# A change to a kernel

A Trainium2 kernel in Tile for eight cores. Each change is traced through the code before it is run; then its result is given, and at the end why.

## The inputs

From the reference program:

~~~python
D_MODEL = 1024
BATCH = 1
SEQ = 256
DEPTH = 2
N_META = 16
Q_BLOCK = 128
N_BRANCH = 4
BRANCH_WIDTH = 512
A_HEADS = 4
A_HEAD_DIM = 64
A_V_DIM = 2 * A_HEAD_DIM
B_HEADS = 4
B_KEY_DIM = 64
B_VAL_DIM = 128
B_GATE_RANK = 16
B_GATE_TAU = 16.0
B_CHUNK = 64
C_HEADS = 4
C_Q_RANK = 256
C_KV_RANK = 128
C_NOPE_DIM = 128
C_ROPE_DIM = 64
C_V_DIM = 128
ROPE_THETA = 10000.0
D_Q_HEADS = 8
D_KV_HEADS = 2
D_HEAD_DIM = 64
WINDOW = 128
N_BUCKETS = 32
MAX_DISTANCE = 128
N_BIAS_COLS = 2 * A_HEADS + D_Q_HEADS
D_FF = 2816
CONV_WIDTH = 3
NORM_EPS = 1e-6
NEG_INF = -1e30
IN_WIDTHS = (
    A_HEADS * 2 * A_HEAD_DIM,
    A_HEADS * 2 * A_HEAD_DIM,
    A_HEADS * A_V_DIM,
    B_HEADS * B_KEY_DIM,
    B_HEADS * B_KEY_DIM,
    B_HEADS * B_VAL_DIM,
    B_HEADS * B_VAL_DIM,
    2 * B_GATE_RANK,
    C_Q_RANK,
    C_KV_RANK,
    C_ROPE_DIM,
    D_Q_HEADS * D_HEAD_DIM,
    D_KV_HEADS * D_HEAD_DIM,
    D_KV_HEADS * D_HEAD_DIM,
    N_BRANCH * D_MODEL,
)
~~~

The reference program's inputs, by name, type and shape, before any split over the cores:

~~~text
x: bfloat16 [1, 256, 1024]
meta_tokens: bfloat16 [16, 1024]
rel_bias_table: bfloat16 [32, 16]
norm_mix_pre: bfloat16 [2, 1024]
norm_mix_post: bfloat16 [2, 1024]
norm_ffn_pre: bfloat16 [2, 1024]
norm_ffn_post: bfloat16 [2, 1024]
w_in: bfloat16 [2, 1024, 8416]
diff_lambda: bfloat16 [2, 4, 64]
diff_subln: bfloat16 [2, 128]
gla_gate_up: bfloat16 [2, 2, 16, 256]
gla_gate_bias: bfloat16 [2, 2, 256]
gla_norm: bfloat16 [2, 128]
mla_q_norm: bfloat16 [2, 256]
mla_w_q_up: bfloat16 [2, 256, 768]
mla_kv_norm: bfloat16 [2, 128]
mla_w_kv_up: bfloat16 [2, 128, 1024]
swa_sinks: bfloat16 [2, 8]
w_branch: bfloat16 [2, 4, 512, 1024]
w_out: bfloat16 [2, 1024, 1024]
ffn_w_up: bfloat16 [2, 1024, 5632]
ffn_conv_w: bfloat16 [2, 3, 5632]
ffn_conv_b: bfloat16 [2, 5632]
ffn_w_down: bfloat16 [2, 2816, 1024]
~~~

## The kernel

This version passes the check below. Parts that the changes do not touch are left out, as marked.

~~~python
import math
from contextlib import nullcontext
import ml_dtypes
import numpy as np
from concourse import mybir
import concourse.bass as bass
A = mybir.ActivationFunctionType
O = mybir.AluOpType
AX = mybir.AxisListType
BF = mybir.dt.bfloat16
F32 = mybir.dt.float32
ALL = [list(range(8))]
T = 272
EPS = 1e-6
NEG = -1e30
CAP = math.exp(44.0)
LNEXP = "natural_log_exp_and_others"
SYNC = mybir.DependencyInfo(mybir.DependencyClass.Sync, mybir.DependencyReason.DATA)
GELU = "gelu_apprx_tanh_and_others"
KCH = [(0, 128), (128, 128), (256, 16)]
QCH = [(0, 128), (128, 128), (240, 32)]
FCH = [(0, 128), (128, 128), (256, 96)]
def input_shard_spec():
    return {}
def _bucket(rel):
    half, max_exact = 16, 8
    ret = np.where(rel > 0, half, 0)
    n = np.abs(rel)
    nf = np.maximum(n, 1).astype(np.float32)
    large = max_exact + (
        np.log(nf / np.float32(max_exact)) / np.float32(math.log(128 / max_exact)) * np.float32(half - max_exact)
    ).astype(np.int32)
    large = np.minimum(large, half - 1)
    return ret + np.where(n < max_exact, n, large)
def _onehots():
    out = np.zeros((33, 544), np.float32)
    for j in range(543):
        rel = j - 271
        out[int(_bucket(np.array(rel))), j] = 1.0
        if abs(rel) > 128:
            out[32, j] = 1.0
    return out
def _rope_table():
    inv = 10000.0 ** (-np.arange(32, dtype=np.float32) / 32)
    ang = np.arange(T, dtype=np.float32)[None, :] * inv[:, None]
    c, s = np.cos(ang), np.sin(ang)
    return np.concatenate([c, c, c, c, -s, s, -s, s], 0).astype(np.float32).reshape(2, 128, T)
def _const_mats():
    ident = np.eye(128, dtype=np.float32)
    anti = ident[::-1]
    sel = np.zeros((128, 4, 34), np.float32)
    sel[0:34, 0] = np.eye(34)
    sel[16:34, 1, 16:34] = np.eye(18)
    sel[0:16, 3, 0:16] = np.eye(16)
    return np.concatenate([ident, anti, sel.reshape(128, 136)], 1).astype(ml_dtypes.bfloat16)
R_NORM = {"norm_mix_pre": 0, "norm_mix_post": 16, "norm_ffn_pre": 32, "norm_ffn_post": 48}
R_QN, R_KVN, R_SUB, R_GLA = 64, 68, 70, 72
SHARE = {
# ... lines 59 to 62 left out
def cw_row(l, j):
    return l * 3 + j if j < 3 else 6 + l
def kernel(tc, ins, outs):
    nc = tc.nc
    V, S, G, PE = nc.vector, nc.scalar, nc.gpsimd, nc.tensor
    pid = nc.partition_id()
    with (
        tc.sbuf_pool(name="const", bufs=1) as kp,
        tc.sbuf_pool(name="wts", bufs=1) as wp,
        tc.sbuf_pool(name="act", bufs=1) as ap_,
        tc.psum_pool(name="ps", bufs=1) as pp,
    ):
        _Kernel(tc, ins, outs, nc, V, S, G, PE, pid, kp, wp, ap_, pp).run()
class _Kernel:
    def __init__(self, tc, ins, outs, nc, V, S, G, PE, pid, kp, wp, sp, pp):
        self.__dict__.update(locals())
        self.t1 = pid < 4
    def mm(self, shape=(128, T), dt=F32):
        return self.pp.tile(list(shape), dt, name="mm", tag="mm", bufs=4)
    def w2(self):
        return self.pp.tile([128, 2, 512], F32, name="w2", tag="w2", bufs=2)
    def st(self, name, shape, dt=BF):
        return self.sp.tile(list(shape), dt, name=name, tag=SHARE.get(name, name))
    def open_window(self, after=None):
        self.gate_inst = self.arrival if after is None else after.name
    def ld_after(self, out, in_, **kw):
        d = self.ld(out, in_, **kw)
        if self.gate_inst is not None:
            self.tc.add_manual_dep(d.ins, self.gate_inst, SYNC)
        return d
    def table(self, name):
        self.tc.keep_in_program_order(self.S.preload_act_table_set(name))
    def ld(self, out, in_, eng=None, **kw):
        return (eng or self.nc.sync).dma_start(out=out, in_=in_, **kw)
    def warm(self, p, n):
        for _ in range(n):
            self.PE.matmul(p, lhsT=self.ones[:, 0:128], rhs=self.ones[:], start=True, stop=True)
    def group(self, lhs, rhs, m=128, n=8, out=None, warm=0):
        p = self.mm((m, T)) if out is None else out
        self.warm(p if out is not None else p[:], warm)
        for c in range(n):
            self.PE.matmul(p if out is not None else p[:], lhsT=lhs(c), rhs=rhs(c), start=(c == 0), stop=(c == n - 1))
        return p
    def constants(self):
        nc, kp = self.nc, self.kp
        V, G, PE, S = self.V, self.G, self.PE, self.S
        ins, pid = self.ins, self.pid
        act = nc.scalar
        rows = kp.tile([128, 128], BF, name="rows")
        V.memset(rows[:], 0.0)
        mats = kp.tile([128, 392], BF, name="mats")
        self.ld(mats[:], nc.inline_tensor(_const_mats(), name="cmats")[:, :], eng=act)
        chunks = lambda t: t[:, :].rearrange("l (c p) -> (l c) p", p=128)
        self.ld(rows[0:16, :], chunks(ins["norm_mix_pre"]), eng=act)
        self.raw = kp.tile([32, 16], BF, name="tabraw")
        self.ld(self.raw[:], ins["rel_bias_table"][:, :], eng=act)
        self.oh = kp.tile([33, 544], BF, name="oh")
        self.ld(self.oh[:], nc.inline_tensor(_onehots().astype(ml_dtypes.bfloat16), name="onehots")[:, :], eng=act)
        hrow = kp.tile([34, 1024], BF, name="hrow")
# ... lines 122 to 127 left out
        mrow = kp.tile([16, 1024], BF, name="mrow")
# ... lines 129 to 131 left out
        self.ones = kp.tile([128, T], BF, name="ones")
        V.memset(self.ones[:], 1.0)
        self.twos = kp.tile([128, 128], BF, name="twos")
        V.memset(self.twos[:], 2.0)
        self.eps = kp.tile([128, 1], F32, name="eps")
        V.memset(self.eps[:], EPS)
        pt = self.mm((128, 128), BF)
        PE.transpose(pt[:, 0:16], rows[0:16, :], self.ident[0:16, 0:16])
        self.vec = kp.tile([128, 128], F32, name="vec")
        V.tensor_copy(self.vec[:, 0:16], pt[:, 0:16])
        ph = self.mm((128, 8, 34))
        sel = mats[:, 256:392]
        for c in range(8):
            PE.matmul(
                ph[:, c, :], lhsT=hrow[:, 128 * c : 128 * c + 128], rhs=sel[0:34, bass.ds(first * 34, 34)],
                start=(c == 0), stop=False,
            )
            PE.matmul(
                ph[:, c, :], lhsT=mrow[:, 128 * c : 128 * c + 128], rhs=sel[0:16, bass.ds(first * 34 + 68, 34)],
                start=False, stop=(c == 7),
            )
        self.h = kp.tile([128, 8, 34], F32, name="h")
        V.tensor_copy(self.h[:], ph[:])
    def early_loads(self):
        nc, kp, ins, pid = self.nc, self.kp, self.ins, self.pid
        chunks = lambda t: t[:, :].rearrange("l (c p) -> (l c) p", p=128)
        rows = self.rows2 = kp.tile([10, 128], BF, name="rows2")
        self.ld(rows[8:10, :], ins["gla_norm"][:, :], eng=nc.gpsimd)
# ... lines 160 to 162 left out
        lamb = self.lamb = kp.tile([128, 2, 2, 2, 64], BF, name="lamb")
# ... lines 164 to 168 left out
        self.rope_own = kp.tile([64, 2, 34], F32, name="rope_own")
        self.ld(self.rope_own[:], rt[:, 0:64, bass.ds(pid * 34, 34)].rearrange("s p t -> p s t"))
        self.rowg = kp.tile([2, 2, 64], BF, name="rowg")
        self.ld(self.rowg[:], ins["gla_gate_bias"][:, :, bass.ds((pid % 4) * 64, 64)])
        self.rows3 = kp.tile([64, 128], BF, name="rows3")
        self.V.memset(self.rows3[:], 0.0)
        self.skall = kp.tile([128, 2, 16], BF, name="skall")
# ... lines 176 to 178 left out
    def bias_values(self):
        nc, kp = self.nc, self.kp
        V, G, PE, S = self.V, self.G, self.PE, self.S
        ins, pid = self.ins, self.pid
        oh, raw = self.oh, self.raw
        tab = kp.tile([33, 8, 2, 2], BF, name="tab")
# ... lines 185 to 189 left out
        mine = kp.tile([33, 4], BF, name="tabmine")
        V.tensor_copy(mine[:], tab[:].rearrange("b c s o -> b (c s o)")[:, bass.ds(pid * 4, 4)])
        tv = kp.tile([4, 544], BF, name="tv")
        for s in range(2):
            p = self.mm((4, 272))
            PE.matmul(p[:], lhsT=mine[:], rhs=oh[:, 272 * s : 272 * s + 272], start=True, stop=True)
            V.tensor_copy(tv[:, 272 * s : 272 * s + 272], p[:])
        self.scr = scr = nc.dram_tensor("biasvals", [4, 544], BF)
        self.ld(scr[:, :], tv[:])
    def bias_tables(self):
        nc, kp = self.nc, self.kp
        V, G, PE, S = self.V, self.G, self.PE, self.S
        ins, pid = self.ins, self.pid
        scr, skall = self.scr, self.skall
        pr = self.mm((128, 10), BF)
        PE.transpose(pr[:], self.rows2[:], self.ident[0:10, 0:10])
        V.tensor_copy(self.vec[:, R_QN : R_QN + 10], pr[:])
        self.lgain = kp.tile([128, 2, 3], F32, name="lgain")
        V.tensor_copy(self.lgain[:, :, 0:2], pr[:, 0:4].rearrange("p (l c) -> p l c", c=2))
        V.tensor_copy(self.lgain[:, :, 2], pr[:, 4:6])
        pt = self.mm((128, 2), BF)
        PE.transpose(pt[:], self.rowg[:].rearrange("l d n -> l (d n)"), self.ident[0:2, 0:2])
        self.gb = kp.tile([128, 2], F32, name="gb")
        V.tensor_copy(self.gb[:], pt[:])
        sk = kp.tile([128, 2, 2], BF, name="skb")
        V.tensor_copy(sk[:], skall[:, :, bass.ds(pid * 2, 2)])
        self.sink = kp.tile([128, 2, 5], F32, name="sink")
# ... lines 217 to 220 left out
        self.nsink = kp.tile([128, 2, 5], F32, name="nsink")
        V.tensor_scalar(self.nsink[:], self.sink[:], -1.0, None, O.mult)
        self.sel3 = kp.tile([64, 16], BF, name="sel3")
        for b in range(2):
# ... lines 225 to 227 left out
        self.Bs = bs = kp.tile([128, 2, 3, T], BF, name="bs")
        def toep(out, row, off, dims):
            b = scr[row, off : off + 1]
            self.ld(out, bass.AP(b.tensor, b.offset, dims), eng=nc.scalar)
# ... lines 232 to 236 left out
    def late_constants(self):
        nc, kp = self.nc, self.kp
        V, G, PE, S = self.V, self.G, self.PE, self.S
        ins, pid = self.ins, self.pid
        self.msk = kp.tile([128, 3, T + 128], BF, name="msk")
        G.memset(self.msk[:], 0.125)
        def select(t, w, cm):
            G.affine_select(
                out=t, in_=t, pattern=[[-cm, w]], compare_op=O.is_ge, fill=0.0, base=0, channel_multiplier=cm
            )
        for i, (k0, n) in enumerate(KCH):
            select(self.msk[0:n, i, k0 : k0 + n], n, 1)
            select(self.msk[0:n, i, T : T + n], n, -1)
        pr = kp.tile([128, 2, 2, 64], F32, name="lampr")
        V.tensor_tensor(pr[:], self.lamb[:, :, :, 0, :], self.lamb[:, :, :, 1, :], O.mult)
        ls = kp.tile([128, 2, 2], F32, name="lams")
        V.tensor_reduce(ls[:], pr[:], AX.X, O.add)
        S.activation(ls[:], ls[:], A.Exp)
        self.nlam = kp.tile([128, 2], F32, name="nlam")
        V.tensor_tensor(self.nlam[:], ls[:, :, 1], ls[:, :, 0], O.subtract)
        self.gsub = kp.tile([128, 2], F32, name="gsub")
        self.lam5 = kp.tile([128, 2, 5], F32, name="lam5")
        V.memset(self.lam5[:], 1.0)
        for l in range(2):
            li = 0.8 - 0.6 * math.exp(-0.3 * l)
            V.tensor_scalar(self.nlam[:, l : l + 1], self.nlam[:, l : l + 1], -li, None, O.add)
            V.tensor_copy(self.lam5[:, l, 2:4], self.nlam[:, l : l + 1].broadcast_to([128, 2]))
            V.tensor_copy(self.lam5[32:64, l, 4:5], self.nlam[32:64, l : l + 1])
            V.tensor_scalar(self.gsub[:, l : l + 1], self.vec[:, R_SUB + l : R_SUB + l + 1], 1.0 - li, None, O.mult)
    def late_rows(self):
        nc, kp = self.nc, self.kp
        ins, pid = self.ins, self.pid
# ... lines 269 to 272 left out
        self.rowsb = rows = kp.tile([8, 2, 352], BF, name="rowsb")
# ... lines 274 to 279 left out
    def conv_constants(self):
        nc, kp = self.nc, self.kp
        V, G, PE, S = self.V, self.G, self.PE, self.S
        ins, pid = self.ins, self.pid
        rows = self.rowsb
        pt = self.mm((128, 64), BF)
        PE.transpose(pt[:], self.rows3[:], self.ident[0:64, 0:64])
        V.tensor_copy(self.vec[:, 16:64], pt[:, 0:48])
        pt = self.mm((128, 8, 8), BF)
        for gv in range(2):
            for i, (f0, n) in enumerate(FCH):
                PE.transpose(pt[0:n, gv * 3 + i, :], rows[:, gv, f0 : f0 + n], self.ident[0:8, 0:8])
        self.vecb = kp.tile([128, 8, 8], F32, name="vecb")
# ... lines 293 to 295 left out
    def cols(self, l, o, n):
        return self.ins["w_in"][l, :, bass.ds(o, n)].rearrange("(c p) n -> p c n", p=128)
    def weights_lat(self, l, W):
        W["lat"] = self.wp.tile([128, 8, 512], BF, name="w_lat%d" % l)
        self.ld_after(W["lat"][:, :, 0:448], self.cols(l, 3104, 448), eng=self.nc.scalar if l == 0 else None)
    def weights_attn(self, l, W):
        h, k = self.pid % 4, self.pid // 4
        def t(name, n):
            return self.wp.tile([128, 8, n], BF, name="%s%d" % (name, l))
        W["qk0"] = t("w_qk0", 256)
        W["v"] = t("w_v", 192)
        W["bd"] = t("w_bd", 224)
        self.ld_after(W["qk0"][:, :, 0:128], self.cols(l, h * 128 + k * 3552, 128))
        self.ld_after(W["qk0"][:, :, 128:256], self.cols(l, h * 128 + k * 2048 + 512, 128))
    def swap(self, t, a, b):
        self.G.tensor_copy(t[:, :, b : b + 32], t[:, :, a + 32 : a + 64])
        self.G.tensor_copy(t[:, :, b + 32 : b + 64], t[:, :, a : a + 32])
    def weights_attn2(self, l, W):
        wp, ins, pid, ld = self.wp, self.ins, self.pid, self.ld_after
        w = ins["w_in"]
        c2, c1 = pid >= 4, pid < 4
        h = pid % 4
        b, v = W["bd"], W["v"]
        def cols(o, n):
            return w[l, :, bass.ds(o, n)].rearrange("(c p) n -> p c n", p=128)
        ld(b[:, :, 192:224], cols(3072, 32), cond=c2)
        ld(b[:, :, 128:192], cols(h // 2 * 64 + 4064, 64), cond=c2)
        if l == 0:
            self.rope = self.kp.tile([128, 2, T], F32, name="rope")
            ld(self.rope[:], self.rt[:, :, :].rearrange("s p t -> p s t"))
        ld(v[:, :, 0:128], cols(h * 128 + (pid // 4) * 1024 + 1024, 128))
        W["qu"] = wp.tile([128, 2, 384], BF, name="w_qu%d" % l)
# ... lines 328 to 331 left out
        W["kvu"] = wp.tile([128, 256], BF, name="w_kvu", tag="w_kvu")
        ld(W["kvu"][:], ins["mla_w_kv_up"][l, :, bass.ds(h * 256, 256)], cond=c1)
        W["gu"] = wp.tile([96, 128], BF, name="w_gu", tag="w_gu")
# ... lines 335 to 337 left out
    def weights_attn3(self, l, W):
        h, c2 = self.pid % 4, self.pid >= 4
        b, v = W["bd"], W["v"]
        self.ld_after(v[:, :, 128:192], self.cols(l, h // 2 * 64 + 4192, 64), cond=c2)
        self.ld_after(b[:, :, 0:64], self.cols(l, h * 64 + 1536, 64), cond=c2)
        self.ld_after(b[:, :, 64:128], self.cols(l, h * 64 + 1792, 64), cond=c2)
    def prep_qu(self, W):
        self.swap(W["qu"], 128, 256)
        self.swap(W["qu"], 128, 320)
        self.G.tensor_copy(W["qu"][:, :, 192:256], W["qu"][:, :, 128:192])
    def weights_gate(self, l, W, e):
        if e == 0:
            W["gate"] = self.wp.tile([128, 8, 2, 256], BF, name="w_gate", tag="w_gate")
        self.ld_after(
            W["gate"][:, :, e, :],
            self.ins["w_in"][l, :, bass.ds(self.branch(e) * 1024 + self.pid // 2 * 256 + 4320, 256)].rearrange(
                "(c p) n -> p c n", p=128
            ),
        )
    def branch(self, e):
        return (self.pid % 2) * 3 if e == 0 else 2 - self.pid % 2
    def weights_merge(self, l, W):
        W["br"] = self.wp.tile([128, 8, 256], BF, name="w_br", tag="w_br")
        for e in range(2):
            self.ld_after(
                W["br"][:, 4 * e : 4 * e + 4, :],
                self.ins["w_branch"][l, bass.ds(self.branch(e), 1), :, bass.ds(self.pid // 2 * 256, 256)].rearrange(
                    "n (h p) d -> p (n h) d", p=128
                ),
            )
    def weights_rest(self, l, W):
        wp, ins, pid, ld = self.wp, self.ins, self.pid, self.ld_after
        W["out"] = wp.tile([128, 8, 1024], BF, name="w_out", tag="w_out")
        for i in range(2):
            ld(
                W["out"][:, 4 * i : 4 * i + 4, :],
                ins["w_out"][l, 512 * i : 512 * i + 512, :].rearrange("(c p) n -> p c n", p=128),
            )
    def weights_up(self, l, W, gv):
        if gv == 0:
            W["up"] = self.wp.tile([128, 8, 2, 352], BF, name="w_up", tag="w_up")
        self.ld_after(
            W["up"][:, :, gv, :],
            self.ins["ffn_w_up"][l, :, bass.ds(self.pid * 352 + 2816 * gv, 352)].rearrange("(c p) n -> p c n", p=128),
        )
    def weights_down(self, l, W):
        wp, ins, pid, ld = self.wp, self.ins, self.pid, self.ld_after
        W["dn"] = wp.tile([128, 3, 1024], BF, name="w_dn", tag="w_dn")
        ld(W["dn"][:, 0:2, :], ins["ffn_w_down"][l, bass.ds(pid * 352, 256), :].rearrange("(c p) n -> p c n", p=128))
        ld(W["dn"][0:96, 2, :], ins["ffn_w_down"][l, bass.ds(pid * 352 + 256, 96), :])
    def allgather(self, name, src, f):
        o = self.st(name, [128, 8, f])
        with self.tc.collective(replica_groups=ALL, shared_outs=[o[:]], sems=1) as cc:
            (r,) = cc.sems
            inc = cc.remote_dma_broadcast_einops(o[:], src, remote_sem=r, repeat="R p f -> S p R f")
            self.arrival = cc.wait_inc(r, inc, acquire=[o[:]]).ins.name
        return o
    def alltoall(self, name, src, f):
        o = self.st(name, [128, 8, f])
        with self.tc.collective(replica_groups=ALL, shared_outs=[o[:]], sems=1) as cc:
            (r,) = cc.sems
            inc = cc.remote_dma_broadcast_einops(o[:], src, remote_sem=r, rearrange="R p S f -> S p R f")
            self.arrival = cc.wait_inc(r, inc, acquire=[o[:]]).ins.name
        return o
    def rstd(self, name, ss, n, width, rows=128):
        r = self.st(name, [128, width], F32)
        self.S.activation(r[0:rows], ss, A.Ln, bias=self.eps[0:rows], scale=1.0 / n)
        self.S.activation(r[0:rows], r[0:rows], A.Exp, scale=-0.5)
        return r
    def token_rstd(self, name, src):
        sq = self.st("tok_sq", [128, 8, 34])
        self.S.activation(sq[:], src, A.Square)
        ss = self.mm((128, 34))
        for c in range(8):
            self.PE.matmul(ss[:], lhsT=self.ones[:, 0:128], rhs=sq[:, c, :], start=(c == 0), stop=(c == 7))
        return self.rstd(name, ss[:], 1024, 34)
    def gain(self, name, l):
        r = R_NORM[name] + 8 * l
        return self.vec[:, r : r + 8].unsqueeze(2).broadcast_to([128, 8, 34])
    def prenorm_gather(self, gname, l):
        V = self.V
        hg = self.st("hg", [128, 8, 34], F32)
        V.tensor_tensor(hg[:], self.h[:], self.gain(gname, l), O.mult)
        r = self.token_rstd("rs_pre", self.h[:])
        return self.emit_u(hg, r, True)
    def emit_u(self, hg, r, split):
        V = self.V
        rb = r[:].unsqueeze(1).broadcast_to([128, 8, 34])
        u = self.st("u_own", [128, 2, 8, 34])
        self.u_first = V.tensor_tensor(u[:, 0], hg[:], rb, O.mult).ins
        if split:
            V.tensor_tensor(hg[:], hg[:], rb, O.mult)
            self.u_last = V.tensor_tensor(u[:, 1], hg[:], u[:, 0], O.subtract).ins
            self.u_own = u
        return self.allgather("u_all", u[:, 0].rearrange("p c t -> p (c t)"), T)
    def sums(self, dst, sq, start, stop):
        for c in range(8):
            self.PE.matmul(
                dst, lhsT=self.ones[:, 0:128], rhs=sq[:, c, :], start=(start and c == 0), stop=(stop and c == 7)
            )
    def before_residual(self, gname, l):
        self.hg0 = self.st("hg0", [128, 8, 34], F32)
        self.V.tensor_tensor(self.hg0[:], self.h[:], self.gain(gname, l), O.mult)
        self.hsq = self.st("hsq", [128, 8, 34])
        self.S.activation(self.hsq[:], self.h[:], A.Square)
    def residual(self, f, scale, gname, l, next_g, next_l, split=False):
        V, S, G = self.V, self.S, self.G
        sq = self.st("tok_sq", [128, 8, 34])
        S.activation(sq[:], f[:], A.Square, scale=scale)
        s3 = self.mm((128, 2, 34))
        if next_g:
            self.sums(s3[:, 1], self.hsq, True, False)
        self.sums(s3[:, 0], sq, next_g is None, True)
        r = self.rstd("rs_post", s3[:, 0], 1024, 34)
        rb = r[:].unsqueeze(1).broadcast_to([128, 8, 34])
        fg = self.st("fg", [128, 8, 34], F32)
        V.scalar_tensor_tensor(fg[:], f[:], scale, self.gain(gname, l), O.mult, O.mult)
        u = None
        if next_g:
            fh = self.st("fh", [128, 8, 34])
            V.tensor_tensor(fh[:], fg[:], self.h[:], O.mult)
            fsq = self.st("fsq", [128, 8, 34])
            S.activation(fsq[:], fg[:], A.Square)
            s4 = self.mm((128, 2, 34))
            self.sums(s4[:, 0], fh, True, False)
            self.sums(s4[:, 1], fsq, False, True)
            hg = self.st("hg", [128, 8, 34], F32)
            G.tensor_tensor(hg[:], fg[:], self.gain(next_g, next_l), O.mult)
# ... lines 466 to 473 left out
            u = self.emit_u(hg, r2, split)
        with self.tc.issue_after(self.u_first) if next_g else nullcontext():
            V.tensor_tensor(fg[:], fg[:], rb, O.mult)
            V.tensor_tensor(self.h[:], self.h[:], fg[:], O.add)
        return u
    def latents(self, l, W, first, second):
        V, S, PE = self.V, self.S, self.PE
        self.swap(W["lat"], 384, 448)
        L = self.mm((128, 4, 2, 34))
# ... lines 483 to 495 left out
        S.activation(sq[:], lf[:, 0:3, :], A.Square)
        ss = self.mm((128, 3, 34))
        for j in range(2):
            for i in range(2):
                PE.matmul(ss[:, j], lhsT=self.ones[:, 0:128], rhs=sq[:, i], start=(i + j == 0), stop=False)
        PE.matmul(ss[:, 2], lhsT=self.twos[:], rhs=sq[:, 2], start=False, stop=True)
        r = self.st("lat_r", [128, 3, 34], F32)
        S.activation(r[:], ss[:], A.Ln, bias=self.eps[:], scale=1.0 / 256)
        with self.tc.issue_after(S.activation(r[:], r[:], A.Exp, scale=-0.5).ins):
            second(p)
        V.tensor_tensor(lf[:, 0:3], lf[:, 0:3], self.lgain[:, l].unsqueeze(2).broadcast_to([128, 3, 34]), O.mult)
# ... lines 507 to 520 left out
    def scores(self, streams):
        PE = self.PE
        ns = len(streams)
        ws = [self.w2() for _ in streams]
        s3 = self.mm((32 * ns, T))
        dst = lambda si, i: ws[si][:, i, 0:T] if i < 2 else s3[32 * si : 32 * si + 32]
        nt = len(streams[0]["q"])
        for i, (q0, n) in enumerate(QCH):
            for j in range(nt):
                for si, s in enumerate(streams):
                    PE.matmul(
                        dst(si, i), lhsT=s["q"][j][:, q0 : q0 + n], rhs=s["k"][j][:, 0:T],
                        start=(j == 0), stop=(j == nt - 1 and s.get("bias") is None),
                    )
            for si, s in enumerate(streams):
                if s.get("bias") is not None:
                    PE.matmul(
                        dst(si, i), lhsT=self.anti[0:n, 128 - n : 128], rhs=self.Bs[0:n, s["bias"], (1, 0, 2)[i], :],
                        start=False, stop=True,
                    )
        return ws, s3
    def softmax(self, tag, sc, l, scale=1.0, sink=False, mult=None, split=False, diag=None):
        V, S = self.V, self.S
# ... lines 544 to 551 left out
        P = self.st("P" + tag, [128, e + 1, T])
        dg = self.st("dg" + tag, [128, e, 128])
        dg3 = self.st("dh" + tag, [nr, 16])
        def shift(a, b):
            if scale != 1.0:
                V.tensor_scalar(m[:, a:b], m[:, a:b], scale, None, O.mult)
            if sink:
                V.tensor_tensor(m[:, a:b], m[:, a:b], self.nsink[:, l, a:b], O.min)
        def ends(a, b):
            if sink:
                V.tensor_tensor(z[:, a:b], z[:, a:b], es[:, a:b], O.add)
            V.reciprocal(z[:, a:b], z[:, a:b])
            if mult is not None:
                V.tensor_tensor(z[:, a:b], z[:, a:b], mult[:, a:b], O.mult)
        for si in range(ns):
            if split:
                for j in range(2):
                    V.tensor_reduce(
                        m[:, 2 * si + j : 2 * si + j + 1], ws[si][:, j, 0:T], AX.X, O.max, negate=True
                    )
            else:
                V.tensor_reduce(m[:, 2 * si : 2 * si + 2], ws[si][:, :, 0:T], AX.X, O.max, negate=True)
            shift(2 * si, 2 * si + 2)
            if sink and si == ns - 1:
# ... lines 576 to 582 left out
            if si == 0:
                V.tensor_reduce(m[0:nr, e : e + 1], s3[:], AX.X, O.max, negate=True)
                shift(e, e + 1)
        self.exp_last = S.activation(
            P[0:nr, e, :], s3[:], A.Exp, bias=m[0:nr, e : e + 1], scale=scale, accum_out=z[0:nr, e : e + 1]
        ).ins
        def finish():
            if ns > 1:
                ends(0, 2)
            for j in range(e):
                if j == 2 * ns - 2:
                    ends(2 * ns - 2, e + 1)
                (diag or V).tensor_scalar(dg[:, j, :], self.ident, z[:, j : j + 1], None, O.mult)
            self.dg_last = (diag or V).tensor_scalar(dg3[:], self.sel3[0:nr, :], z[0:nr, e : e + 1], None, O.mult).ins
            return P, dg, dg3
        return finish
    def transposed(self, tag, sm, group):
        P, dg, dg3 = sm
        e = P.shape[1] - 1
        a, b = 32 * group[0], 32 * group[-1] + 32
        out = []
        for c, (k0, n) in enumerate(KCH):
            pt = self.mm((n, T))
            for i in range(2):
                for si in group:
                    self.PE.matmul(
                        pt[:, 128 * i : 128 * i + 128], lhsT=P[:, 2 * si + i, k0 : k0 + n], rhs=dg[:, 2 * si + i, :],
                        start=(i == 0 and si == group[0]), stop=False,
                    )
            self.PE.matmul(pt[:, 256:T], lhsT=P[a:b, e, k0 : k0 + n], rhs=dg3[a:b, :], start=False, stop=True)
            t = self.st("T%s%d" % (tag, c), [n, T])
            if c == 1:
                self.V.tensor_copy(t[:], pt[:])
            else:
                self.S.activation(t[:], pt[:], A.Copy)
            out.append(t)
        return out
    def head_norm(self, tag, o, g, width=T):
        sq = self.st("hsq" + tag, [128, T])
        self.S.activation(sq[:], o, A.Square)
        ss = self.mm()
        self.ss_ins = self.PE.matmul(ss[:], lhsT=self.ones[:, 0:128], rhs=sq[:], start=True, stop=True).ins
        return self.rstd("hrs" + tag, ss[:], 128, T)
    def values(self, name, lhs, rhs, nd):
        p = self.mm((128, 3, 128))
        for c, (k0, n) in enumerate(KCH):
            for d in range(nd):
                self.PE.matmul(
                    p[0:n, c, :], lhsT=lhs(d, slice(k0, k0 + n)), rhs=rhs(d), start=(d == 0), stop=(d == nd - 1)
                )
        t = self.st(name, [128, 3, 128])
        with self.tc.issue_after(self.exp_last):
            self.S.activation(t[:, 0:2], p[:, 0:2], A.Copy)
            self.S.activation(t[0:16, 2], p[0:16, 2], A.Copy)
        return [t[0:n, c, :] for c, (k0, n) in enumerate(KCH)]
    def arm_ac(self, l, W, uc, q16, kr, o0, gate):
        V, S, PE = self.V, self.S, self.PE
        self.prep_qu(W)
        A_ = self.scores(
# ... lines 642 to 645 left out
        def qup(o):
            return self.group(lambda i: W["qu"][:, ks[i][0], o : o + 128], lambda i: lt[:, ks[i][1]], n=4)
        def pair(name, p, rows=128, scale=1.0):
            hi, lo = self.st(name + "h", [128, T]), self.st(name + "l", [rows, T])
            S.activation(hi[:], p, A.Copy, scale=scale)
            V.scalar_tensor_tensor(lo[:], p[0:rows], scale, hi[0:rows], O.mult, O.subtract)
            return hi, lo
        smA = self.softmax("A", A_, l, mult=self.lam5[:, l], split=True)
        av = self.values("av", lambda d, k: uc[:, d, k], lambda d: W["v"][:, d, 0:128], 8)
        qp = qup(128)
        qpf = self.st("qpf", [128, T], F32)
# ... lines 657 to 660 left out
        V.tensor_tensor(qpf[:], qpf[:], qsf[:], O.add)
        kn = self.group(lambda i: W["kvu"][:, 0:128], lambda i: lt[:, 2 + 4 * i], n=2)
        knh, knl = pair("kn", kn[:])
        qn = qup(0)
# ... lines 665 to 667 left out
        self.G.tensor_copy(klc[:].rearrange("p (r t) -> p r t", t=34), lt[:, 2])
        kpc = self.st("kpc", [128, T])
        self.G.tensor_copy(kpc[:].rearrange("p (r t) -> p r t", t=34), lt[:, 3])
        smA = smA()
        pt = self.transposed("A", smA, (0, 1))
        C_ = self.scores(
            [{
                "q": [qnh[:], qnl[:], qnh[:], qph[:], qpl[:]],
                "k": [knh[:], knh[:], knl[:], kpc[:], kpc[0:64]],
            }]
        )
        o = self.mm()
        for c, (k0, n) in enumerate(KCH):
            PE.matmul(o[:], lhsT=av[c], rhs=pt[c][:], start=(c == 0), stop=(c == 2))
        r = self.head_norm("A", o[:], None)
        oa = self.st("oA0", [128, T], F32)
        V.tensor_scalar(oa[:], o[:], self.gsub[:, l : l + 1], None, O.mult)
        V.tensor_tensor(o0[:], oa[:], r[:], O.mult)
        smC = self.softmax("C", C_, l, split=True)
        with self.tc.issue_after(self.ss_ins):
            gate(0, True)
            gate(1, True)
        cv = self.values("cv", lambda d, k: klc[:, k], lambda d: W["kvu"][:, 128:256], 1)
        smC = smC()
        return smC, cv
    def tail_c(self, smC, cv, o1, fill):
        pt = self.transposed("C", smC, (0,))
        o = self.mm()
        for c, (k0, n) in enumerate(KCH):
            last = self.PE.matmul(o[:], lhsT=cv[c], rhs=pt[c][:], start=(c == 0), stop=(c == 2)).ins
        self.V.tensor_copy(o1[:], o[:])
        with self.tc.issue_after(last):
            fill(0)
            fill(1)
    def arm_db(self, l, W, us, uc, q16, kr, o0, gate):
        V, S, G, PE = self.V, self.S, self.G, self.PE
        bd = W["bd"]
        twice = lambda p, o: [
            PE.matmul(
                p[64 * d : 64 * d + 64, :], lhsT=bd[:, c, o : o + 64], rhs=us(c), start=(c == 0), stop=(c == 7)
            )
            for c in range(8) for d in range(2)
        ]
        kg = self.group(lambda c: bd[:, c, 128:224], us, m=96)
        dkt = self.st("dkt", [128, T])
        for d in range(2):
            S.activation(dkt[64 * d : 64 * d + 64], kg[0:64], A.Copy)
        glt = self.st("glt", [96, T])
        S.activation(glt[64:96], kg[64:96], A.Copy)
        bv = []
        def bvals(c):
            k0, n = KCH[c]
            p = self.mm((n, 192))
            for d in range(8):
                PE.matmul(p[:], lhsT=uc[:, d, k0 : k0 + n], rhs=W["v"][:, d, :], start=(d == 0), stop=(d == 7))
            t = self.st("bv%d" % c, [n, 192])
            with self.tc.issue_after(self.exp_last):
                S.activation(t[:], p[:], A.Copy)
            bv.append(t)
        la, ab = self.st("la", [128, T], F32), self.st("absx", [128, T], F32)
        pre = self.mm()
        PE.matmul(pre[:], lhsT=W["gu"][64:96], rhs=glt[64:96], start=True, stop=True)
        gb = self.gb[:, l : l + 1]
        S.activation(ab[:], pre[:], A.Abs, bias=gb)
        D_ = self.scores(
            [{"q": [q16[64 * m : 64 * m + 64]], "k": [dkt[64 * m : 64 * m + 64]], "bias": m} for m in range(2)]
        )
        V.tensor_scalar(la[:], pre[:], gb, 0.0, O.add, O.min)
        S.activation(ab[:], ab[:], A.Exp, scale=-1.0)
        S.activation(ab[:], ab[:], A.Ln, bias=1.0)
        smD = self.softmax("D", D_, l, sink=True)
        for c in range(3):
            bvals(c)
        V.tensor_tensor(la[:], la[:], ab[:], O.subtract)
        Bx = self.st("Bx", [128, T], F32)
        V.tensor_tensor_scan(Bx[:], self.onesf[:], la[:], 0.0, O.mult, O.add)
        V.tensor_tensor(Bx[64:128], la[64:128], Bx[64:128], O.subtract)
        smD = smD()
        bqk = self.w2()
        bq, bk = bqk[:, 0, 0:T], bqk[:, 1, 0:T]
        twice(bk, 64)
        twice(bq, 0)
        ref = self.st("gref", [128, 3], F32)
        for d in range(2):
            p = slice(64 * d, 64 * d + 64)
            V.tensor_copy(ref[p, 0:2], Bx[p, 63 + d : 192 + d : 128])
            V.tensor_copy(ref[p, 2:3], Bx[p, 263 + d : 264 + d])
        pos = self.st("gpos", [128, 2, 3], F32)
        for i in range(2):
            V.tensor_scalar(pos[:, i], ref[:], (1.0 / 16, -1.0 / 16)[i], None, O.mult)
        ke = self.st("ke", [128, T])
        kx = self.kx
        for i, (k0, n) in enumerate(KCH):
            S.activation(
                ke[:, k0 : k0 + n], Bx[:, k0 : k0 + n], A.Exp, bias=pos[:, 0, i : i + 1], scale=-1.0 / 16
            )
        for d in range(2):
            p = slice(64 * d, 64 * d + 64)
            V.scalar_tensor_tensor(kx[p, d, :], ke[p, :], CAP, bk[p, :], O.min, O.mult)
        tps = [self.transposed("D0", smD, (0,))]
        qe = self.st("qe", [128, 3, T])
        qx = self.st("qx", [128, 3, T])
        for i in range(3):
            q_last = (
                S.activation(qe[:, i, :], Bx[:], A.Exp, bias=pos[:, 1, i : i + 1], scale=1.0 / 16).ins,
                V.scalar_tensor_tensor(qx[:, i, :], qe[:, i, :], CAP, bq, O.min, O.mult).ins,
            )
        tps.append(self.transposed("D1", smD, (1,)))
        gate(0, True)
        od = self.mm()
        for c, (k0, n) in enumerate(KCH):
            for m in range(2):
                last = PE.matmul(
                    od[64 * m : 64 * m + 64, :], lhsT=bv[c][:, 128:192], rhs=tps[m][c][:], start=(c == 0), stop=(c == 2)
                ).ins
        V.tensor_copy(o0[:], od[:])
        xs = []
        for i, (k0, n) in enumerate(KCH):
            e = k0 + n
            x = self.mm((n, T + n))
            PE.matmul(x[:, 0:e], lhsT=kx[:, 1, k0:e], rhs=qx[:, i, 0:e], start=True, stop=True)
            if e < T:
                PE.matmul(x[:, e:T], lhsT=kx[:, 0, k0:e], rhs=qx[:, i, e:T], start=True, stop=True)
            PE.matmul(x[:, T : T + n], lhsT=kx[:, 0, k0:e], rhs=qx[:, i, k0:e], start=True, stop=True)
            att = self.st("att%d" % i, [n, T + n])
            att_last = V.tensor_tensor(att[:], x[:], self.msk[0:n, i, 0 : T + n], O.mult).ins
            xs.append(att)
        sg = self.st("sg", [128, T], F32)
        G.tensor_scalar(sg[:], kr[:], -1.0, 40.0, O.mult, O.min)
        with self.tc.issue_after(q_last[0]):
            S.activation(sg[:], sg[:], A.Exp)
            S.activation(sg[:], sg[:], A.Ln, bias=1.0)
            S.activation(sg[:], sg[:], A.Exp, scale=-1.0)
        rt = self.st("brt", [128, T], F32)
        with self.tc.issue_after(att_last):
            V.scalar_tensor_tensor(rt[:], kr[:], self.vec[:, R_GLA + l : R_GLA + l + 1], sg[:], O.mult, O.mult)
        return bv, xs, rt
    def tail_b(self, l, bv, xs, rt, o1, gate, fill):
        V, S, PE = self.V, self.S, self.PE
        ob = self.mm()
        for i, (k0, n) in enumerate(KCH):
            PE.matmul(ob[:], lhsT=bv[i][:, 0:128], rhs=xs[i][:, 0:T], start=(i == 0), stop=False)
            PE.matmul(
                ob[:, k0 : k0 + n], lhsT=bv[i][:, 0:128], rhs=xs[i][:, T : T + n], start=False, stop=(i == 2)
            )
        V.tensor_tensor(rt[:], rt[:], ob[:], O.mult)
        r = self.head_norm("B", ob[:], None)
        with self.tc.issue_after(self.ss_ins):
            gate(1, True)
            fill(0)
            fill(1)
        V.tensor_tensor(o1[:], rt[:], r[:], O.mult)
    def layer(self, l, W):
        V, S, PE, G = self.V, self.S, self.PE, self.G
        u_all = self.prenorm_gather("norm_mix_pre", 0) if l == 0 else self.u_next
        self.open_window(self.u_last if l == 0 else None)
        if l == 0:
            self.weights_attn2(0, W)
            with self.tc.issue_after(self.u_last):
                self.bias_tables()
        else:
            self.weights_gate(l, W, 0)
        u = u_all[:].rearrange("p r (c t) -> p r c t", c=8)
        us = lambda c: u[:, :, c, :]
        q16 = self.st("q16", [128, T])
        kr = self.st("kr", [128, T])
        qk = W["qk0"]
        def first():
            return self.group(lambda c: qk[:, c, 0:128], us)
        def second(p):
            S.activation(q16[:], p[:], A.Copy, scale=0.125)
            p = self.group(lambda c: qk[:, c, 128:256], us)
            S.activation(kr[:], p[:], A.Copy)
        self.latents(l, W, first, second)
        if l == 0:
            with self.tc.issue_after(self.lat_last):
                self.late_constants()
        self.open_window()
        if l == 0:
            self.weights_attn3(0, W)
            self.weights_gate(l, W, 0)
        self.weights_gate(l, W, 1)
        self.weights_merge(l, W)
        self.weights_rest(l, W)
        if l == 0:
            self.late_rows()
        uc = self.st("uc", [128, 8, T])
        for c in range(8):
            dst = uc[:, c, :].rearrange("p (r t) -> p r t", t=34)
            G.tensor_copy(dst, u[:, :, c, :])
        o0 = self.st("o0", [128, T])
        o1 = self.st("o1", [128, T])
        gr = self.st("gr", [128, 2, T], F32)
        logits = lambda n, out=None: self.group(
            lambda c: W["gate"][:, c, n // 2, 128 * (n % 2) : 128 * (n % 2) + 128], us, out=out
        )
        def gate(n, ac=False):
            p = logits(n)
            if ac:
                S.activation(gr[:, n], p[:], A.Copy)
            else:
                V.tensor_copy(gr[:, n], p[:])
        with self.tc.If(self.t1) as cmp:
            smC, cv = self.arm_ac(l, W, uc, q16, kr, o0, gate)
        with cmp.Else():
            bv, xs, rt = self.arm_db(l, W, us, uc, q16, kr, o0, gate)
        tg = self.st("tg", [128, 4, T])
        g0 = self.allgather("oAD", o0[:], T)
        self.open_window()
        late = self.w2()
        def fill(n):
            logits(2 + n, late[:, n, 0:T])
        def tanh():
            self.table(GELU)
            self.tc.keep_in_program_order(S.activation(tg[:, 0:2], gr[:], A.Tanh, scale=0.5))
        with self.tc.If(self.t1) as cmp:
            self.tail_c(smC, cv, o1, fill)
            tanh()
        with cmp.Else():
            self.tail_b(l, bv, xs, rt, o1, gate, fill)
            tanh()
        g1 = self.allgather("oCB", o1[:], T)
        self.open_window()
        self.weights_down(l, W)
        if l == 0:
            self.conv_constants()
        self.before_residual("norm_ffn_pre", l)
        S.activation(tg[:, 2:4], late[:, :, 0:T], A.Tanh, scale=0.5)
        mg = self.st("mg", [128, 8, 2, 34])
        own = (self.pid % 2) * 4
        my = []
        for n in range(4):
            e, half = n // 2, n % 2
            g = (g0, g1)[e][:, bass.ds(own, 4), :]
            y = self.group(
                lambda c: W["br"][:, 4 * e + c, 128 * half : 128 * half + 128], lambda c: g[:, c, :], n=4, warm=3 if n == 2 else 0
            )
            m = self.st("my%d" % n, [128, T], F32)
            V.scalar_tensor_tensor(m[:], tg[:, n], 1.0, y[:], O.add, O.mult)
            my.append(m)
            if e:
                three = lambda t: t[:].rearrange("p (s t) -> p s t", t=34)
                V.tensor_tensor(mg[:, :, half, :], three(my[half]), three(m), O.add)
        self.table(LNEXP)
        mr = self.alltoall("mg_rx", mg[:].rearrange("p s e t -> p s (e t)"), 68)
        self.open_window()
        self.weights_up(l, W, 0)
        self.weights_up(l, W, 1)
        if l == 0:
            self.W1 = {}
            self.weights_lat(1, self.W1)
        ms = self.st("ms", [128, 4, 2, 34])
        pair = mr[:].rearrange("p (j b) f -> p j b f", b=2)
        V.tensor_tensor(ms[:].rearrange("p j e t -> p j (e t)"), pair[:, :, 0, :], pair[:, :, 1, :], O.add)
        f = self.mm((128, 8, 34))
        self.warm(f[:].rearrange("p c t -> p (c t)"), 8)
        for c in range(8):
            for k in range(8):
                PE.matmul(
                    f[:, c, :], lhsT=W["out"][:, k, 128 * c : 128 * c + 128], rhs=ms[:, k // 2, k % 2, :],
                    start=(c == 0 and k == 0), stop=(c == 7 and k == 7),
                )
        uf = self.residual(f, 0.5, "norm_mix_post", l, "norm_ffn_pre", l)
        self.open_window()
        if l == 0:
            self.weights_attn(1, self.W1)
            self.weights_attn2(1, self.W1)
            self.weights_attn3(1, self.W1)
        self.table(GELU)
        uf = uf[:].rearrange("p r (c t) -> p r c t", c=8)
        if l == 0:
            self.before_residual("norm_mix_pre", 1)
        fs = []
        for i, (f0, n) in enumerate(FCH):
            cv = []
            for gv in range(2):
                p = self.group(lambda c: W["up"][:, c, gv, f0 : f0 + n], lambda c: uf[:, :, c, :], m=n, warm=22 if i + gv == 0 else 0)
                w = lambda j: self.vecb[0:n, gv * 3 + i, cw_row(l, j) : cw_row(l, j) + 1]
                t = self.st("cv%d%d" % (i, gv), [n, T], F32)
                S.activation(t[:], p[:], A.Identity, scale=w(1), bias=w(3))
                if gv and i < 2:
                    t0 = self.st("tap%d" % i, [n, T], F32)
                    S.activation(t0[:, 1:T], p[:, 0 : T - 1], A.Copy, scale=w(0))
                    G.tensor_tensor(t[:, 1:T], t[:, 1:T], t0[:, 1:T], O.add)
                else:
                    V.scalar_tensor_tensor(t[:, 1:T], p[:, 0 : T - 1], w(0), t[:, 1:T], O.mult, O.add)
                V.scalar_tensor_tensor(t[:, 0 : T - 1], p[:, 1:T], w(2), t[:, 0 : T - 1], O.mult, O.add)
                cv.append(t)
            S.activation(cv[0][:], cv[0][:], A.Gelu_apprx_tanh)
            f = self.st("ff%d" % i, [n, T])
            (V if i == 2 else G).tensor_tensor(f[:], cv[0][:], cv[1][:], O.mult)
            fs.append((f, n))
        parts = [self.st("part%d" % j, [128, 8, 4, 34]) for j in range(2)]
        down = lambda p, c, i: PE.matmul(
            p, lhsT=W["dn"][0 : fs[i][1], i, 128 * c : 128 * c + 128], rhs=fs[i][0][:], start=(i == 0), stop=(i == 2)
        )
# ... lines 964 to 967 left out
        for j in range(2):
            src = wide[j][:, :, 0:T].rearrange("p c (s t) -> p s c t", t=34)
            dst = parts[0][:, :, 2 * j : 2 * j + 2, :]
            S.activation(dst, src, A.Copy) if j else V.tensor_copy(dst, src)
        for c in range(4, 8):
            p = self.mm()
            for i in range(3):
                down(p[:], c, i)
            src = p[:].rearrange("p (s t) -> p s t", t=34)
            dst = parts[1][:, :, c - 4, :]
            S.activation(dst, src, A.Copy) if c % 2 else V.tensor_copy(dst, src)
        self.table(LNEXP)
        rc = [self.st("part_rx%d" % j, [128, 8, 136]) for j in range(2)]
        with self.tc.collective(replica_groups=ALL, shared_outs=[t[:] for t in rc], sems=2) as cc:
            incs = [
                cc.remote_dma_broadcast_einops(
                    rc[j][:], parts[j][:].rearrange("p s c t -> p s (c t)"), remote_sem=cc.sems[j],
                    rearrange="R p S f -> S p R f",
                )
# ... lines 987 to 990 left out
        if l:
            self.token_major_h()
        f = self.mm((128, 8, 34))
        self.warm(f[:].rearrange("p c t -> p (c t)"), 8 if l else 14)
        for j in range(2):
            for r in range(8):
# ... lines 997 to 1000 left out
        if l == 0:
            self.u_next = self.residual(f, 1.0, "norm_ffn_post", l, "norm_mix_pre", 1, split=True)
        else:
            self.last_residual(f, l)
    def token_major_h(self):
        G, PE = self.G, self.PE
# ... lines 1007 to 1019 left out
    def last_residual(self, f, l):
        V, S, PE = self.V, self.S, self.PE
# ... lines 1022 to 1024 left out
        V.tensor_tensor(fg[:], f[:], self.gain("norm_ffn_post", l), O.mult)
        ss = self.mm((34, 1))
        for c in range(8):
            PE.matmul(ss[:], lhsT=sq[:, c, :], rhs=self.ones[:, 0:1], start=(c == 0), stop=(c == 7))
# ... lines 1029 to 1038 left out
    def run(self):
        nc, V, S, PE = self.nc, self.V, self.S, self.PE
        self.onesf = self.kp.tile([128, T], F32, name="onesf")
        self.G.memset(self.onesf[:], 1.0)
        self.kx = self.kp.tile([128, 2, T], BF, name="kx")
        self.G.memset(self.kx[:], 0.0)
        self.gate_inst = None
        self.constants()
        W0 = {}
# ... lines 1048 to 1054 left out
        fin = [self.wp.tile([34, 8, 512], BF, name="fin%d" % j, tag=("w_out", "w_up")[j]) for j in range(2)]
        with self.tc.collective(replica_groups=ALL, shared_outs=[t[:] for t in fin], sems=2) as cc:
            incs = [
                cc.remote_dma_broadcast_einops(
# ... lines 1059 to 1070 left out
~~~

## The check

Each version is built for the chip and then run in the instruction-level simulator with its race detector on. The run must end, and the outputs must be finite and agree with the reference within bounds. A version can fail by a data race, a semaphore race, a deadlock, NaN or inf, wrong values, a read of memory that it has not written, or a refusal by the build. The simulator fills memory that was never written with NaN and refuses most reads of bytes that still belong to an earlier tile. Tile gives a tile its slot at its first write; tiles of one tag take their slots in the order in which the code first writes them, while other ready work may be reordered; a deadlock over slots is found when the kernel is built. The race detector takes semaphore waits and drains, with what follows from them, as order. Queue order serves between TensorE's matmuls and transposes, except in the row-tile case below; on another engine it does not order a compute instruction's write after an earlier compute instruction's read, whatever the distance. It also counts as data races, when nothing orders them, two engines on one PSUM bank and 32-partition quadrant, reads included; two matmuls from different row tiles of one tiling mode into one bank and quadrant; and two Pool instructions in which different Q7 cores both read or both write the same 16 partitions, the cores being counted from each operand's start partition. A wait on an engine's compute instruction covers its earlier compute instructions. Most reads of SBUF or PSUM bytes last written under another tensor's name are refused, padding included.

## Change 1, to the kernel above

~~~diff
--- before.py
+++ after.py
@@ -788,10 +788,12 @@
             PE.matmul(x[:, 0:e], lhsT=kx[:, 1, k0:e], rhs=qx[:, i, 0:e], start=True, stop=True)
             if e < T:
                 PE.matmul(x[:, e:T], lhsT=kx[:, 0, k0:e], rhs=qx[:, i, e:T], start=True, stop=True)
-            PE.matmul(x[:, T : T + n], lhsT=kx[:, 0, k0:e], rhs=qx[:, i, k0:e], start=True, stop=True)
+            sc_last = PE.matmul(x[:, T : T + n], lhsT=kx[:, 0, k0:e], rhs=qx[:, i, k0:e], start=True, stop=True).ins
             att = self.st("att%d" % i, [n, T + n])
             att_last = V.tensor_tensor(att[:], x[:], self.msk[0:n, i, 0 : T + n], O.mult).ins
             xs.append(att)
+        with self.tc.issue_after(sc_last):
+            gate(1, part=0)
         sg = self.st("sg", [128, T], F32)
         G.tensor_scalar(sg[:], kr[:], -1.0, 40.0, O.mult, O.min)
         with self.tc.issue_after(q_last[0]):
@@ -807,13 +809,14 @@
         ob = self.mm()
         for i, (k0, n) in enumerate(KCH):
             PE.matmul(ob[:], lhsT=bv[i][:, 0:128], rhs=xs[i][:, 0:T], start=(i == 0), stop=False)
-            PE.matmul(
+            last = PE.matmul(
                 ob[:, k0 : k0 + n], lhsT=bv[i][:, 0:128], rhs=xs[i][:, T : T + n], start=False, stop=(i == 2)
-            )
+            ).ins
+        with self.tc.issue_after(last):
+            gate(1, part=1)
+        r = self.head_norm("B", ob[:], None)
         V.tensor_tensor(rt[:], rt[:], ob[:], O.mult)
-        r = self.head_norm("B", ob[:], None)
         with self.tc.issue_after(self.ss_ins):
-            gate(1, True)
             fill(0)
             fill(1)
         V.tensor_tensor(o1[:], rt[:], r[:], O.mult)
@@ -861,8 +864,21 @@
         logits = lambda n, out=None: self.group(
             lambda c: W["gate"][:, c, n // 2, 128 * (n % 2) : 128 * (n % 2) + 128], us, out=out
         )
-        def gate(n, ac=False):
-            p = logits(n)
+        parts = {}
+        def gate(n, ac=False, part=None):
+            if part is None:
+                p = logits(n)
+            else:
+                if part == 0:
+                    parts[n] = self.mm()
+                p = parts[n]
+                for c in range(4 * part, 4 * part + 4):
+                    PE.matmul(
+                        p[:], lhsT=W["gate"][:, c, n // 2, 128 * (n % 2) : 128 * (n % 2) + 128], rhs=us(c),
+                        start=(c == 0), stop=(c == 7),
+                    )
+                if part == 0:
+                    return
             if ac:
                 S.activation(gr[:, n], p[:], A.Copy)
             else:
~~~

### Trace

1. Hunks in order.
 - arm_db: the last x matmul is named `sc_last`, and `gate(1, part=0)` is added after the att loop under `issue_after(sc_last)`. It touches one PSUM tile of tag mm (4 slots, one bank each), `W["gate"]` half 0 and `us(c)`.
 - tail_b: `last` names the final ob matmul, `gate(1, part=1)` follows it, the rt multiply moves below `head_norm`, and the old `gate(1, True)` goes.
 - layer: a dict `parts` is added and `gate` gets a `part` argument. Part 0 allocates and writes c = 0..3; part 1 writes c = 4..7 and copies into `gr[:, 1]`.

2. Python names. `parts = {}` is a local of `layer`, and later in the same function stands `parts = [self.st("part%d" % j, ...) for j in range(2)]`. Does gate ever see the list? Both names are one closure cell, but the reassignment comes in the feed-forward part, after every gate call of that layer. The next layer makes a new cell. `parts[1]` is set in arm_db and read in tail_b, both traced in this order because both branches are traced on the build. `PE` is bound by `V, S, PE, G = ...` at the head of `layer`. `.ins` on a matmul is used in `head_norm` as well. Names hold.

3. Operands. The added matmul reads `W["gate"][:, c, n // 2, 128 * (n % 2) : ...]`. With n = 1 that is half 0, columns 128..255: lhsT is [128, 128], rhs `us(c)` is [128, 8, 34] = 272 columns, output [128, 272] fp32 = 1088 bytes, within a 2 KiB bank. These are the operands that `logits(1)` used. `W["gate"][:, :, 0, :]` was loaded by `weights_gate(l, W, 0)`, traced before the arms, and `gate(0, True)` in arm_db already reads that half. Every byte read has a writer under its own name.

4. The accumulation. Trips: c = 0 has start true; c = 1, 2, 3 neither; then c = 4, 5, 6 neither, c = 7 stop. Between part 0 and part 1 come other starts: the ob group has start at i = 0. Could that clear the bits of the half sum? The Trainium skill's page on PSUM says a first matmul clears bits of its own 2 KiB bank in the quadrants it writes, and only that bank. PSUM tiles are padded to a bank, and ob is another live tile, so it lies in another bank. `ss` and `late` likewise. The half sum stays, and c = 4 adds onto it. The two halves sum the same eight products in the same order as before.

5. Slots of mm in arm_db. Late order of first writes: gate(0)'s p, od, x0, x1, x2, then the held tile, call it H. With x0, x1, x2 possibly unread, H takes the slot that od or an earlier tile frees. od is freed by `V.tensor_copy(o0[:], od[:])`, which depends on nothing after it. x tiles are freed by the att multiplies, which need x and msk only. The edge from `sc_last` to H's matmuls points forward on TensorE, so there is no cycle. After H the arm writes no further mm tile.

6. H stays live across the end of the first If, the gather of o0, and the second If, whose then-branch is scheduled first. Does tail_c starve? Its mm tiles are pt0, pt1, pt2 from `transposed`, then o: four tiles with three slots free while H is held, since H's last reader is the copy in tail_b. pt0, pt1 and pt2 take the three. o needs a fourth. If slots were handed out in strict rotation, o would land on H's slot and wait for an instruction in the Else branch: a deadlock found at the build. But slots come from a pool of free ones, with a wait where none is free. pt0 is released by `self.S.activation(t[:], pt[:], A.Copy)`, which needs only pt0's own matmuls, so o takes that slot. In fact o's first matmul reads `pt[0][:]`, the SBUF copy of pt0, and so comes after that release anyway. Three slots suffice.

7. tail_b slots. H holds one, ob a second, ss of `head_norm` a third; one spare besides. `fill` writes `late`, tag w2. No wait points backward: part 1 needs `last`, `last` needs bv and xs from the first If, and the copy of H follows c = 7.

8. Crossing the two If blocks. On cores 0 to 3 the first If takes arm_ac, which writes `gr[:, 1]` through `gate(1, True)` whole; H is neither written nor read there. On cores 4 to 7 both Else branches run, since both test `self.t1`. So no core reads a half sum that it did not begin. bv, xs and rt cross the same way, with writer in one Else and reader in the next.

9. The copy of H. With part = 1 and `ac` false the code falls through to `V.tensor_copy(gr[:, n], p[:])`: VectorE reads one PSUM tensor and writes fp32 SBUF, which is legal. It was ScalarE before. `gr[:, 0]` is still written by ScalarE in arm_db, disjoint bytes. `tanh` reads all of `gr` on ScalarE, formerly after a ScalarE write, now after a VectorE write. Is a semaphore missing there? Tile tracks reads after writes per access and emits the wait; no hand-written semaphore went with the removed call.

10. ob has two readers on two engines: the ScalarE Square inside `head_norm` and `V.tensor_tensor(rt[:], rt[:], ob[:], O.mult)`. The page on PSUM makes two engines on one bank and quadrant a collision, reads included. The order is swapped, now Square first. Tile serialises any same-bank pair of two engines within a tensor, whichever is traced first. The VectorE multiply waits for the Square, and the final `o1` multiply reads rt after it. Values are unaffected.

11. `issue_after(last)` in tail_b puts an edge on instructions of TensorE only, so the VectorE copy inside the block gets no odd edge. head_norm's ss matmul waits for the Square, and the fills follow `self.ss_ins`. Every edge runs in trace direction. Queue order between the four matmuls of part 1 and the ob group is the one TensorE queue, with different banks.

12. Lifetimes of sources. u_all and `w_gate` were read by gate(1) in tail_b before and still are, and `fill` reads both after. Part 0 reads them earlier only. No buffer lives longer than before except H. The SHARE lines are left out, but the change adds no SBUF tile.

13. Weighing. The riskiest new access is H, a PSUM bank held open through tail_c, where only three mm slots remain. It is closed by the copy that frees pt0 before o is first written, given slots from a free pool. The accumulation is closed by bank padding, the swapped reads of ob by the same-bank serialisation. What risk remains is a build deadlock over slots. The forecast is that the version passes.

Verdict before the run: it passes the check (chance of passing: 82 in 100).

### Result

The version was refused by the build.

~~~text
bass_rust.AddressConflictError: PSUM address conflict at byte 0: <flattened_from_branch:tile_context_88_test_kernel:2:0:2048> (collapsed span of a nested block) overlaps tile mm_2032 [0:2048); writes=['I-2033', 'I-2034', 'I-2035', 'I-2036', 'I-2100', 'I-2101', 'I-2102', 'I-2103'], release=['I-2965'], and both can be live at once: neither is done with these bytes (a tile released, other memory past its last access) before every write of the other, as ordered by dependencies, and they are not in branches that exclude each other (end(pred) does not precede start(v)). Other memory read before any write counts as live from the program start. To fix, place one of them at other bytes, or, unless one is memory allocated before this TileContext began, make the later one's writes wait until the earlier one is done.
~~~

## Trying a fix

Tile `mm_2032`, bytes 0 to 2048, is the bank of `parts[1] = self.mm()`. Writes I-2033 to I-2036 are the four matmuls of `gate(1, part=0)` in `arm_db`; I-2100 to I-2103 are those of `gate(1, part=1)` in `tail_b`; I-2965 is its release. The other party is a branch's span, collapsed to the same bank; the message does not say which branch, likely the `tail_c` arm, whose `transposed` tiles and `o` use four `mm` banks. The line at fault is `parts[n] = self.mm()` with its early return: it leaves a rotating PSUM tile open from one If to the next. Four `mm` and two 2-bank `w2` slots fill all eight banks, so no bank can be reserved. Each half must close its own group inside its arm; `gr[:, 1]`, fp32 SBUF already living across both Ifs, can carry the half sum.

~~~diff
--- before.py
+++ after.py
@@ -865,20 +865,15 @@
             lambda c: W["gate"][:, c, n // 2, 128 * (n % 2) : 128 * (n % 2) + 128], us, out=out
         )
-        parts = {}
         def gate(n, ac=False, part=None):
             if part is None:
                 p = logits(n)
             else:
-                if part == 0:
-                    parts[n] = self.mm()
-                p = parts[n]
-                for c in range(4 * part, 4 * part + 4):
-                    PE.matmul(
-                        p[:], lhsT=W["gate"][:, c, n // 2, 128 * (n % 2) : 128 * (n % 2) + 128], rhs=us(c),
-                        start=(c == 0), stop=(c == 7),
-                    )
-                if part == 0:
-                    return
-            if ac:
+                p = self.group(
+                    lambda c: W["gate"][:, 4 * part + c, n // 2, 128 * (n % 2) : 128 * (n % 2) + 128],
+                    lambda c: us(4 * part + c), n=4,
+                )
+            if part:
+                V.tensor_tensor(gr[:, n], gr[:, n], p[:], O.add)
+            elif ac:
                 S.activation(gr[:, n], p[:], A.Copy)
             else:
~~~

Each half now starts and stops its own four-matmul group and is read by VectorE within the same arm, so no `mm` tile crosses an If. `gr[:, 1]` is written in `arm_db` before `tail_b` adds to it, and the add has one PSUM input. `tail_b` needs three `mm` tiles of four, and SBUF gains none. The fp32 sum changes only its rounding order. What remains is a second fault behind the refusal, such as the swapped readers of `ob`; that looks unlikely. Chance of passing: 87 in 100.

The patched version passed the check.

The pass confirms that the build accepts the split once each half is summed and read within its own arm; nothing was run on a chip. It does not show which branch owned the span. The patch cures the fault. It gives up the single PSUM accumulation and adds a VectorE add. "use four `mm` banks" says too much: `tail_c` writes four `mm` tiles, and `o` may reuse the bank of an earlier one. "so no bank can be reserved" holds only for the present slot counts of the tags `mm` and `w2`.

## Why change 1 failed

By Tile's documentation an If is scheduled as a discrete unit. The rule that decides the case comes from the message: a nested block's PSUM use counts as one collapsed span, and a tile on those bytes must be finished before the other's writes, or the reverse, unless the two lie in branches that exclude each other. Before the change, `gate(1, True)` opened, summed and copied its tile within one arm of one If.

On a chip. The build refuses this version, so no program exists and nothing reaches a chip.

The trace in hindsight. Step 6 went wrong. It quoted `pt0 is released by` and concluded "Three slots suffice", which assumes that the second If is placed with one mm slot withheld for a tile opened inside an arm of the first. That was never tested. Counting slots asked only whether a free one exists, not whether a nested block's span avoids the one that is taken. Step 4 has the same assumption in "ob is another live tile, so it lies in another bank". Step 7 has it too, where it counts H, ob and ss as three separate slots with one spare, and so has the "different banks" of step 11.

Step 8 argued from which arm a core runs, which is true at run time but does not settle placement at build time: the build still found that H and the nested block's span can both be live at once and are not in branches that exclude each other. Its comparison with bv, xs and rt is true of writer and reader but does not carry over to H: those come from `self.st`, so they are SBUF tiles, not slots of the PSUM tag mm. The patched version relies on that difference, since its half sum crosses in `gr`, an SBUF tile declared by `self.st` before both Ifs.

The printed code shows the pattern: in the passing kernel each printed `self.mm()` tile inside an arm is written and read in that arm, and `late` comes from a `self.w2()` call between the two Ifs, outside both, is first written by `fill` in the arms of the second and is read after its join. Step 13 ranked the right tile but let it close.

To carry over. When a change splits an accumulation over two `tc.If` blocks, check whether the PSUM tile first written in an arm of the first is still live in the second. Free slots in the tag do not show that the nested block's own PSUM span avoids it.
